# A change to a kernel

A Trainium2 kernel in Tile. Each change is traced through the code before it is run; then its result is given, and at the end why.

## The inputs

From the reference program:

~~~python
D_MODEL = 1024
BATCH = 1
SEQ = 512
DEPTH = 1
N_HEADS = 8
HEAD_DIM = 64
N_KV = 2
GQA = N_HEADS // N_KV
CMP_BLOCK = 32
CMP_STRIDE = 16
SLC_BLOCK = 64
N_SLC = 16
WINDOW = 512
Q_BLOCK = 128
SLC_Q_BLOCK = 64
FORCE_SCORE = 1e4
SCALE = 1.0 / math.sqrt(HEAD_DIM)
CONV_WIDTH = D_MODEL
CONV_K = 3
D_FF = 4 * D_MODEL
EPS = 1e-6
NEG_INF = -1e30
QW = N_HEADS * HEAD_DIM
KVW = N_KV * HEAD_DIM
SPLITS = (QW, KVW, KVW, KVW, KVW, KVW, KVW, 3 * N_HEADS,
          CONV_WIDTH, CONV_WIDTH, CONV_WIDTH, D_MODEL, D_MODEL)
PROJ_WIDTH = sum(SPLITS)
SPLIT_POINTS = tuple(int(v) for v in np.cumsum(SPLITS)[:-1])
kernel_name = "hybrid_nsa_shortconv_gated_block"
_drawn_inputs = setup_inputs
def setup_inputs(seed: int = 0) -> dict:
    key = jax.random.key(seed)
    ks = jax.random.split(key, 16)
    nrm = jax.random.normal
    L = DEPTH
    return {
        "x": nrm(ks[0], (BATCH, SEQ, D_MODEL), jnp.float32),
        "norm1_g": 1.0 + 0.1 * nrm(ks[1], (L, D_MODEL), jnp.float32),
        "w_in": nrm(ks[2], (L, D_MODEL, PROJ_WIDTH), jnp.float32) * D_MODEL ** -0.5,
        "q_norm_g": 1.0 + 0.1 * nrm(ks[3], (L, HEAD_DIM), jnp.float32),
        "k_norm_g": 1.0 + 0.1 * nrm(ks[4], (L, 3, HEAD_DIM), jnp.float32),
        "cmp_pos_k": 0.1 * nrm(ks[5], (L, CMP_BLOCK, HEAD_DIM), jnp.float32),
        "cmp_pos_v": 0.1 * nrm(ks[6], (L, CMP_BLOCK, HEAD_DIM), jnp.float32),
        "w_cmp_k": nrm(ks[7], (L, CMP_BLOCK * HEAD_DIM, HEAD_DIM), jnp.float32) * (CMP_BLOCK * HEAD_DIM) ** -0.5,
        "w_cmp_v": nrm(ks[8], (L, CMP_BLOCK * HEAD_DIM, HEAD_DIM), jnp.float32) * (CMP_BLOCK * HEAD_DIM) ** -0.5,
        "conv_w": nrm(ks[9], (L, CONV_K, CONV_WIDTH), jnp.float32) * CONV_K ** -0.5,
        "w_branch_a": nrm(ks[10], (L, QW, D_MODEL), jnp.float32) * QW ** -0.5,
        "w_branch_b": nrm(ks[11], (L, CONV_WIDTH, D_MODEL), jnp.float32) * CONV_WIDTH ** -0.5,
        "w_out": nrm(ks[12], (L, D_MODEL, D_MODEL), jnp.float32) * D_MODEL ** -0.5,
        "norm2_g": 1.0 + 0.1 * nrm(ks[13], (L, D_MODEL), jnp.float32),
        "w_up": nrm(ks[14], (L, D_MODEL, D_FF), jnp.float32) * D_MODEL ** -0.5,
        "w_down": nrm(ks[15], (L, D_FF, D_MODEL), jnp.float32) * D_FF ** -0.5,
    }
def setup_inputs(seed=0):
    import zlib
    import numpy as np
    out = dict(_drawn_inputs(seed))
    spreads = {}
    factors = {'q_norm_g': 3.747, 'k_norm_g': 4.887, 'cmp_pos_k': 8.0}
    for name, (base, spread) in spreads.items():
        noise = np.random.default_rng([zlib.crc32(name.encode()), seed]).standard_normal(out[name].shape)
        drawn = base * np.exp(spread * noise) if base else spread * noise
        out[name] = __import__('jax').numpy.asarray(drawn.astype(out[name].dtype))
    for name, factor in factors.items():
        out[name] = (out[name] * factor).astype(out[name].dtype)
    return out
~~~

## The kernel

This version passes the check below. Parts that the changes do not touch are left out, as marked.

~~~python
from contextlib import ExitStack
import concourse.bass as bass
import concourse.tile as tile
from concourse import mybir
F32 = mybir.dt.float32
F32R = mybir.dt.float32r
AF = mybir.ActivationFunctionType
ALU = mybir.AluOpType
AX = mybir.AxisListType
PSUM = bass.MemoryType.PSUM
P = 128
S = 512
DM = 1024
NH = 8
HD = 64
NT = S // P
NKO = DM // P
NFF = 4 * DM // P
EPS = 1e-6
NEG = -1.0e30
WMAX = 1024
Q0, KC0, VC0, KS0, VS0, KW0, VW0, G0 = 0, 512, 640, 768, 896, 1024, 1152, 1280
CB0, CC0, CX0, GA0, GB0 = 1304, 2328, 3352, 4376, 5400
C_POSK, C_POSV, C_GQ, C_GK, C_CW = 0, 16, 32, 33, 36
C_QS, C_SL, C_DD, C_DR, C_DC, C_MK, C_ID = 60, 68, 76, 588, 1100, 1228, 1356
C_G1 = C_ID + P
C_ALL = C_G1 + NKO
class Weights:
    def __init__(self, nc, raw, hl, flat, plan):
        self.nc, self.raw, self.hl, self.flat = nc, raw, hl, flat
        self.plan = plan
        self.at = 0
        self.loaded = {}
        self.parts = {}
        self.nl = 0
        self.wide = 1 << 30
        self.home = {}
        self.depth = 2
        self.step = 0
        self.ns = 0
    def dram(self, n):
        src = self.flat[self.at : self.at + P * n].rearrange("(p n) -> p n", p=P)
        self.at += P * n
        return src
    def load_to(self, i):
        while self.nl <= min(i, len(self.plan) - 1):
            e = self.plan[self.nl]
            n = e.shape[1]
            t = self.raw.tile([P, WMAX], F32, name="w_raw", tag="w_raw")
            for v in [slice(0, 512), slice(512, n)] if self.nl == 0 else [slice(0, n)]:
                self.nc.sync.dma_start(t[:, v], e[:, v])
            self.loaded[self.nl] = t[:, :n]
            self.nl += 1
    def split_step(self):
        nc, k = self.nc, self.ns
        if k >= len(self.plan):
            return
        if self.step == 0:
            self.load_to(k)
            pool = self.home.get(k, self.hl)
            hi = pool.tile([P, WMAX], F32R, name="w_hi", tag="w_hi")
            lo = pool.tile([P, WMAX], F32R, name="w_lo", tag="w_lo")
            self.parts[k] = (hi, lo)
        hi, lo = self.parts[k]
        t = self.loaded[k]
        n = t.shape[1]
        if k >= self.wide:
            v = slice(0, n)
        else:
            v = slice(0, n // 2) if self.step < 2 else slice(n // 2, n)
        if self.step % 2 == 0:
            nc.scalar.activation(hi[:, v], t[:, v], AF.Copy)
        else:
            nc.vector.tensor_tensor(lo[:, v], t[:, v], hi[:, v].bitcast(F32), ALU.subtract)
        self.step = (self.step + 1) % (2 if k >= self.wide else 4)
        if self.step == 0:
            self.loaded.pop(k)
            self.ns += 1
            self.load_to(self.ns + self.depth)
    def split_to(self, i):
        while self.ns <= min(i, len(self.plan) - 1):
            self.split_step()
    def get(self, i):
        self.split_to(i)
        return self.parts[i]
def layer(tc, flat, sizes, x, cst, wck, wcv, g2, out):
    nc = tc.nc
    top = ExitStack()
    def pool(name, bufs=1, psum=False, side=None, dram=False):
        kw = dict(name=name, bufs=bufs, reuse_waits="tile")
        if psum:
            kw["space"] = PSUM
        if dram:
            kw["space"] = bass.MemoryType.DRAM
        if side:
            kw["side"] = side
        es = ExitStack()
        p = es.enter_context(tc.tile_pool(**kw))
        return p, es.close
    top.enter_context(tc.manual_schedule())
    cp, close_cp = pool("cp")
    wraw, close_wraw = pool("wraw", 5)
    whl, close_whl = pool("whl", 4)
    xtp, close_xtp = pool("xtp")
    qkv, close_qkv = pool("qkv")
    sp, close_sp = pool("sp", side="right")
    pre, close_pre = pool("pre")
    ps_t, close_ps_t = pool("ps_t", 2, psum=True, side="left")
    ps_tr, close_ps_tr = pool("ps_tr", 2, psum=True, side="left")
    ps_acc, close_ps_acc = pool("ps_acc0", 4, psum=True, side="left")
    W = Weights(nc, wraw, whl, flat, [])
    W.plan = [W.dram(n) for n in sizes]
    dr, close_dr = pool("dr", dram=True)
    sums = []
    W.wide = len(W.plan)
    for g in range(4):
        for what in ("u", "d"):
            b11, b12, b21, b22 = (W.dram(2048) for _ in range(4))
            t1, t2, t3, t4 = t = [
                dr.tile([P, 2048], F32, name=f"t{what}{k + 1}_{g}") for k in range(4)
# ... lines 121 to 123 left out
            def half(c, *ms):
                return [m[:, c * 1024 : (c + 1) * 1024] for m in ms]
            if what == "d":
                for m in (b11, b21, t1, t2, b22, t3, t4):
                    W.plan += half(0, m) + half(1, m)
            elif g:
                for c in range(2):
                    W.plan += half(c, b11, t1, t2, b22, t3, b21, t4)
            else:
                W.plan += half(0, b11, b21) + half(1, b11, b21) + half(0, t1) + half(1, t1) + half(0, t2, b22, t3)
                W.plan += half(1, t2) + half(0, t4) + half(1, t3, b22, t4)
    xs = [sp.tile([P, DM], F32, name=f"x{c}") for c in range(NT)]
    busy = sp.tile([P, 256], mybir.dt.int32, name="busy")
    nc.gpsimd.iota(busy, [[17749, 256]], base=1065353216, channel_multiplier=7001)
    busy = busy.bitcast(F32)
    cs = qkv.tile([P, C_ID], F32, name="cs")
    q_ss = qkv.tile([P, NT, NH], F32, name="q_ss")
    k_ss = qkv.tile([P, NT, 4], F32, name="k_ss")
    gq8 = qkv.tile([P, NH], F32, name="gq8")
    cst_s = qkv.tile([P, NT, NH], F32, name="cst_s")
    nst = qkv.tile([P, 4, 2, NT], F32, name="nst")
    qkv.tile([P, 56], F32, name="even")
    ident_g1 = cp.tile([P, P + NKO], F32, name="ident_g1")
    ident, g1t = ident_g1[:, :P], ident_g1[:, P:]
    warm_eps = cp.tile([P, 2], F32, name="warm_eps")
    warm, eps = warm_eps[:, 0:1], warm_eps[:, 1:2]
    nc.vector.memset(warm, 1.0)
    nc.vector.memset(eps, EPS)
    nc.scalar.activation(warm, warm, AF.Sqrt)
    def load_x(c):
        nc.sync.dma_start(xs[c], x[c * P : (c + 1) * P, :])
    def load_half(c, b):
        v = slice(b * 512, b * 512 + 512)
        nc.sync.dma_start(xs[c][:, v], x[c * P : (c + 1) * P, v])
    load_half(0, 0)
    nc.scalar.dma_start(ident_g1, cst[:, C_ID:])
    nc.scalar.dma_start(k_ss[:16, 1, 0:1], W.plan[0].rearrange("(a b) n -> a b n", a=16)[:, 0, 0:1])
    load_half(1, 0)
    W.load_to(1)
    load_half(0, 1)
    load_half(1, 1)
    W.load_to(3)
    wck_t = pre.tile([P, 16, HD], F32, name="wck_t")
    wcv_t = pre.tile([P, 16, HD], F32, name="wcv_t")
    junk = sp.tile([P, DM], F32, name="junk")
    tx = sp.tile([P, DM], F32, name="tx")
    st2 = k_ss[:, 0, 0:2]
    st1 = cp.tile([P, NT], F32, name="st1")
    xh = xtp.tile([P, NKO, S], F32R, name="xh")
    xl = xtp.tile([P, NKO, S], F32R, name="xl")
    def rms_scale(dst, ss, n):
        nc.scalar.activation(dst, ss, AF.Sqrt, scale=1.0 / n, bias=eps[: dst.shape[0]])
        nc.vector.reciprocal(dst, dst)
    idle = ps_acc.tile([P, 512], F32, name="acc", tag="acc")
    for _ in range(3):
        nc.tensor.matmul(idle[:, :256], busy[:, :P], busy, start=True, stop=True)
    g1p = [ps_t.tile([P, 512], F32, name="g1p", tag="acc") for _ in range(2)]
    def norm_half(c, b):
        v = slice(b * 512, b * 512 + 512)
        nc.vector.scalar_tensor_tensor(
            xs[c][:, v], xs[c][:, v], st1[:, c : c + 1], g1p[b], op0=ALU.mult, op1=ALU.mult
        )
    def square(c):
        nc.scalar.activation(junk, xs[c], AF.Square, accum_out=st1[:, c : c + 1])
    def scale_rows(c):
        for b in range(2):
            norm_half(c, b)
    first = [ps_acc.tile([P, 4, P], F32, name="acc", tag="acc") for _ in range(2)]
    second = [ps_tr.tile([P, 4, P], F32, name="ptr", tag="tr") for _ in range(2)]
    raw = (first, second)
    def half_square(c, b):
        v = slice(b * 512, b * 512 + 512)
        nc.scalar.activation(junk[:, v], xs[c][:, v], AF.Square, accum_out=(st1, st2)[b][:, c : c + 1])
    def half_scale(c, b):
        v = slice(b * 512, b * 512 + 512)
        nc.vector.tensor_tensor((xs[0], tx)[c][:, v], xs[c][:, v], g1p[b], ALU.mult)
    def half_turn(c, b):
        src = xs[c] if b == 0 else (xs[0], tx)[c]
        for k in range(4):
            ko = 4 * b + k
            nc.tensor.transpose(raw[c][b][:, k, :], src[:, ko * P : (ko + 1) * P], ident)
    def raw_parts(c, kp):
        t = slice(c * P, (c + 1) * P)
        for ko in (2 * kp, 2 * kp + 1):
            nc.scalar.activation(xh[:, ko, t], raw[c][0][:, ko, :], AF.Copy, scale=g1t[:, ko : ko + 1])
        for ko in (2 * kp + 1, 2 * kp):
            nc.vector.scalar_tensor_tensor(
                xl[:, ko, t], raw[c][0][:, ko, :], g1t[:, ko : ko + 1], xh[:, ko, t].bitcast(F32),
                op0=ALU.mult, op1=ALU.subtract,
            )
    def part(c, b, src):
        return xh[:, 4 * b : 4 * b + 4, c * P : (c + 1) * P], xl[:, 4 * b : 4 * b + 4, c * P : (c + 1) * P], src[b]
    def high(c, b, src):
        h, _, m = part(c, b, src)
        nc.scalar.activation(h, m, AF.Copy)
    def low(c, b, src):
        h, l, m = part(c, b, src)
        nc.vector.tensor_tensor(l, m, h.bitcast(F32), ALU.subtract)
    def parts(c, src):
        for b in range(2):
            high(c, b, src)
            low(c, b, src)
    def blocks(m):
        return [m[:, b * 512 : b * 512 + 512].rearrange("p (k t) -> p k t", t=P) for b in range(2)]
    def transposed(src):
        pts = []
        for b in range(2):
            pt = ps_tr.tile([P, 4, P], F32, name="ptr", tag="tr")
            for k in range(4):
                ko = 4 * b + k
                nc.tensor.transpose(pt[:, k, :], src[:, ko * P : (ko + 1) * P], ident)
            pts.append(pt)
        return pts
    def scale_blocks(c, dst, src):
        row = busy[:, c * P : (c + 1) * P]
        for k in range(4):
            nc.vector.scalar_tensor_tensor(
                dst[0][:, k, :], src[0][:, k, :], g1t[:, k : k + 1], row, op0=ALU.mult, op1=ALU.mult
            )
        nc.vector.tensor_tensor(dst[1], src[1], row.unsqueeze(1).to_broadcast([P, 4, P]), ALU.mult)
    def mm3(ps, a, b, start, stop, **kw):
        nc.tensor.matmul(ps, a[0], b[0], start=start, stop=False, **kw)
        nc.tensor.matmul(ps, a[0], b[1], start=False, stop=False, **kw)
        nc.tensor.matmul(ps, a[1], b[0], start=False, stop=stop, **kw)
    q_sb = pre.tile([P, NT, 512], F32, name="q_sb")
    sq = pre.tile([P, 512], F32, name="sq")
    for c in range(2):
        half_square(c, 0)
        half_turn(c, 0)
    for ko in range(NKO):
        o = ko % 4 * P
        nc.tensor.transpose(
            g1p[ko // 4][:, o : o + P], g1t[:, ko : ko + 1].to_broadcast([P, P]), ident
        )
    for c in range(2):
        raw_parts(c, 0)
    W.split_to(0)
    for c in range(2):
        raw_parts(c, 1)
    load_x(2)
    load_x(3)
    nc.sync.dma_start(cs, cst[:, :C_ID])
    nc.sync.dma_start(wck_t, wck.rearrange("p (l e) -> p l e", e=HD))
    nc.sync.dma_start(wcv_t, wcv.rearrange("p (l e) -> p l e", e=HD))
    W.split_to(1)
    def xpart(ko, c):
        t = slice(c * P, (c + 1) * P)
        return xh[:, ko, t], xl[:, ko, t]
    q_ps = {}
    def q_product(c, ko, order=((0, 0), (0, 1), (1, 0))):
        if c not in q_ps:
            q_ps[c] = ps_acc.tile([P, 512], F32, name="acc", tag="acc")
        hl = W.get(ko // 2)
        w = slice(ko % 2 * 512, ko % 2 * 512 + 512)
        x2 = xpart(ko, c)
        for i, j in order:
            nc.tensor.matmul(
                q_ps[c], x2[i], hl[j][:, w],
                start=ko == 0 and (i, j) == (0, 0), stop=ko == NKO - 1 and (i, j) == order[-1],
            )
    late = ((0, 0), (1, 0), (0, 1))
    def q_products(c, kp):
        for ko in (2 * kp, 2 * kp + 1):
            q_product(c, ko)
    def q_finish(c):
        ps = q_ps[c]
        r = 1.0 if c > 1 else st1[:, c : c + 1]
        nc.scalar.activation(q_sb[:, c, :], ps, AF.Copy, scale=r)
        nc.scalar.activation(sq, ps, AF.Square, scale=r)
        nc.vector.tensor_reduce(
            q_ss[:, c, :], sq.rearrange("p (h d) -> p h d", d=HD), AX.X, ALU.add
        )
    for ko in range(2):
        for c in range(2):
            q_product(c, ko, late[:2])
        for c in range(2):
            q_product(c, ko, late[2:])
    for c in range(2):
        half_square(c, 1)
    nc.gpsimd.tensor_tensor(st1[:, 0:2], st1[:, 0:2], st2, ALU.add)
    for c in range(2):
        half_scale(c, 1)
    q_product(0, 2, late)
    q_product(0, 3, late)
    q_product(1, 2)
    for c in range(2):
        half_turn(c, 1)
    q_product(1, 3)
    W.split_to(2)
    for c in range(2):
        high(c, 1, raw[c])
        low(c, 1, raw[c])
    W.split_to(3)
    q_products(0, 2)
    square(2)
    rms_scale(st1[:, 0:3], st1[:, 0:3], DM)
    scale_rows(2)
    for dst, src in zip(blocks(tx), second):
        nc.scalar.activation(dst, src, AF.Copy)
    q_products(1, 2)
    q_product(0, 6)
    pt = ps_tr.tile([P, 4, P], F32, name="ptr", tag="tr")
    for c in range(2):
        nc.tensor.transpose(pt[:, c, :], st1[:, c : c + 1].to_broadcast([P, P]), ident)
    nc.scalar.activation(busy, pt[:, 0:2, :].rearrange("p c t -> p (c t)"), AF.Copy)
    scale_blocks(0, blocks(xs[0]), first)
    square(3)
    rms_scale(st1[:, 3:4], st1[:, 3:4], DM)
    q_product(0, 7)
    parts(2, transposed(xs[2]))
    scale_rows(3)
    q_finish(0)
    q_products(1, 3)
    q_finish(1)
    q_products(2, 0)
    parts(0, blocks(xs[0]))
    q_products(2, 1)
    parts(3, transposed(xs[3]))
    scale_blocks(1, blocks(tx), blocks(tx))
    parts(1, blocks(tx))
    for c, kp in ((2, 2), (2, 3), (3, 0), (3, 1), (3, 2), (3, 3)):
        q_products(c, kp)
        if c == 3 and kp < 3:
            W.split_to(4 + kp)
        if kp == 3:
            q_finish(c)
    rms_scale(q_ss, q_ss, HD)
    for c in range(NT):
        v = q_sb[:, c, :].rearrange("p (h d) -> p h d", d=HD)
        (nc.gpsimd if c % 2 else nc.vector).tensor_tensor(
            v, v, q_ss[:, c, :].unsqueeze(2).to_broadcast([P, NH, HD]), ALU.mult
        )
    close_sp()
    W.depth = 4
    zp, close_zp = pool("zp", side="right")
    cvp, close_cvp = pool("cvp", 2, side="right")
    def sums_late(u):
        for (k, m), (k2, m2) in zip(((4, 0), (6, 1), (5, 2), (7, 3)), ((4, 1), (6, 2), (5, 4), (7, 5))):
            for h in u:
                nc.scalar.dma_start(h[k], h[m])
                nc.gpsimd.dma_start(h[k2], h[m2], accum_op=ALU.add)
                yield
    def sums_by_dma(sets):
        for u in sets:
            for k, m in ((4, 0), (6, 1), (5, 2), (7, 3)):
                for h in u:
                    nc.sync.dma_start(h[k], h[m])
                    yield
            for k, m in ((4, 1), (6, 2), (5, 4), (7, 5)):
                for h in u:
                    nc.gpsimd.dma_start(h[k], h[m], accum_op=ALU.add)
                    yield
    def sums_by_dve(sets, bufs):
        jobs = [h for u in sets for h in u] + [None]
        move = nc.sync.dma_start
        def add(a, b):
            nc.vector.tensor_tensor(a, a, b, ALU.add)
# ... lines 381 to 383 left out
        for i, j in enumerate(jobs[:-1]):
# ... lines 385 to 388 left out
            ):
                if a:
                    f(*a)
                elif jobs[i + 1]:
                    move(bufs[1 - i % 2][f], jobs[i + 1][f])
                yield
    bg = [iter(()), 1.0, 0.0]
    each = [0.7]
    def background(steps, pace):
        for _ in bg[0]:
            pass
        bg[:] = steps, pace, 0.0
    def tick(us):
        bg[2] += us
        while bg[2] >= bg[1]:
            bg[2] -= bg[1]
            next(bg[0], None)
# ... lines 406 to 409 left out
    def later(k, fn):
        due.append((pos[0] + k, fn))
    def slot(us=None):
        pos[0] += 1
        tick(each[0] if us is None else us)
        for d in [d for d in due if d[0] <= pos[0]]:
            due.remove(d)
            d[1]()
        if items and items[0][0] <= pos[0]:
            items.pop(0)[1]()
    def drain():
        while items or due:
            slot(0)
    def tile_t(ci, rhs, nko, psp, tag="acc"):
        ps = psp.tile([P, S], F32, name="acc", tag=tag)
        tile_t_into(ps, ci, rhs, nko)
        return ps
    def tile_t_into(ps, ci, rhs, nko, n0=0, n1=S, ahead=2):
        hi, lo = W.get(ci)
        for ko in range(nko):
            w = slice(ko * P, (ko + 1) * P)
            mm3(
                ps[:, n0:n1],
                (hi[:, w], lo[:, w]),
                (rhs[0][:, ko, n0:n1], rhs[1][:, ko, n0:n1]),
                ko == 0,
                ko == nko - 1,
            )
            if W.ns <= ci + ahead and ko % 2 == 0:
                W.split_step()
            slot()
        W.split_to(ci + ahead)
    KAB = {}
    for nm in ("ka", "kb", "va", "vb"):
        KAB[nm] = pre.tile([P, 8, 2, 32], F32, name=nm)
        if nm[1] == "b":
            nc.gpsimd.memset(KAB[nm][:, :, :, 31:32], 0.0)
    def cmp_rows(ps, nm, cpos):
        k = 0
        for half, ab in enumerate("ab"):
            dst = KAB[nm + ab]
            n = 32 - half
            for g in range(2):
                for par in range(2):
                    o = slice(par * HD, (par + 1) * HD)
                    src = ps[g * HD : (g + 1) * HD, :].rearrange(
                        "d (c l two) -> d two l c", two=2, l=8
# ... lines 457 to 462 left out
    ci = 4
    ps = tile_t(ci, (xh, xl), NKO, ps_t)
    ci += 1
    cmp_rows(ps, "k", C_POSK)
    kn = pre.tile([P, NT, 4, 2, HD], F32, name="kn")
    gates = cp.tile([P, NT, 24], F32, name="gates")
    V = qkv.tile([P, NT, 4, 2, HD], F32R, name="V")
    KS1 = [qkv.tile([P, 2 * S], F32R, name=f"KS1_{i}") for i in range(2)]
    KS2 = [qkv.tile([P, 2 * S], F32R, name=f"KS2_{i}") for i in range(2)]
    QS = [qkv.tile([P, S], F32R, name=f"QS_{h}") for h in range(NH)]
    nc.vector.tensor_scalar(
        gq8, cs[:, C_QS : C_QS + NH], cs[:, C_GQ : C_GQ + 1], None, op0=ALU.mult
    )
    def q_item(hp):
        pt = ps_tr.tile([P, 4, P], F32, name="ptr", tag="tr")
        for c in range(NT):
            nc.tensor.transpose(pt[:, c, :], q_sb[:, c, hp * P : (hp + 1) * P], ident)
        flat_pt = pt.rearrange("p c t -> p (c t)")
        both = []
        for e in range(2):
            h = 2 * hp + e
            a, b = slice(e * HD, (e + 1) * HD), slice((1 - e) * HD, (2 - e) * HD)
            both.append((h, a, b, gq8[a, h : h + 1]))
        for h, a, _, sc in both:
            nc.scalar.activation(QS[h][a, :], flat_pt[a, :], AF.Copy, scale=sc)
        for h, a, b, sc in both:
            nc.vector.scalar_tensor_tensor(
                QS[h][b, :], flat_pt[a, :], sc, QS[h][a, :].bitcast(F32),
                op0=ALU.mult, op1=ALU.subtract,
            )
    def k_item(i):
        br, g = i // 2, i % 2
        pt = ps_tr.tile([P, 4, P], F32, name="ptr", tag="tr")
        for c in range(NT):
            nc.tensor.transpose(
                pt[:, c if br else NT - 1 - c, :],
                kn[:, c, i, :, :].rearrange("p a d -> p (a d)"),
                ident,
# ... lines 501 to 503 left out
        k1, k2 = (t[g][:, br * S : (br + 1) * S] for t in (KS1, KS2))
        nc.scalar.activation(k1, flat_pt, AF.Copy, scale=sc)
        nc.vector.scalar_tensor_tensor(
            k2, flat_pt, sc, k1.bitcast(F32), op0=ALU.mult, op1=ALU.subtract
        )
    kcn = pre.tile([64, 2, HD], F32, name="kcn")
    vcn = pre.tile([64, 2, HD], F32R, name="vcn")
    kc_ss = pre.tile([64, 1], F32, name="kc_ss")
    KC = qkv.tile([P, 2, 2, 32], F32R, name="KC")
    VC = qkv.tile([P, 2, 2, HD], F32R, name="VC")
    nc.gpsimd.memset(VC.bitcast(F32), 0.0)
    def compress(ps, nm, w):
        for l in range(16):
            src = KAB[nm + "ab"[l // 8]][:, l % 8, :, :].rearrange("p g c -> p (g c)")
            nc.tensor.matmul(ps, src, w[:, l, :], start=(l == 0), stop=(l == 15))
    def cmp_k():
        ps = ps_tr.tile([P, S], F32, name="ptr", tag="tr")
        compress(ps[:64, :HD], "k", wck_t)
        nc.scalar.activation(kcn[:, 0, :], ps[:64, :HD], AF.Square, accum_out=kc_ss)
        rms_scale(kc_ss, kc_ss, HD)
        for a in range(2):
            nc.vector.tensor_scalar(kcn[:, a, :], ps[:64, :HD], kc_ss, None, op0=ALU.mult)
    def cmp_v():
        ps = ps_tr.tile([P, S], F32, name="ptr", tag="tr")
        compress(ps[:64, :HD], "v", wcv_t)
        nc.scalar.activation(vcn[:, 0, :], ps[:64, :HD], AF.Copy)
        nc.vector.tensor_tensor(
            vcn[:, 1, :], ps[:64, :HD], vcn[:, 0, :].bitcast(F32), ALU.subtract
        )
        for g in range(2):
            src = vcn[32 * g : 32 * g + 32, :, :].bitcast(F32)
            nc.scalar.activation(VC[32 * g : 32 * g + 32, g, :, :], src, AF.Copy)
            nc.vector.tensor_copy(VC[64 + 32 * g : 96 + 32 * g, g, 0, :], src[:, 0, :])
    def cmp_kt():
        pt = ps_tr.tile([P, 4, P], F32, name="ptr", tag="tr")
        nc.tensor.transpose(pt[:, 0, :64], kcn.rearrange("p a d -> p (a d)"), ident[:64, :64])
        sc = cs[:, C_GK : C_GK + 1]
        src = pt[:, 0, :64].rearrange("p (g c) -> p g c", g=2)
        nc.scalar.activation(KC[:, :, 0, :], src, AF.Copy, scale=sc)
        nc.vector.scalar_tensor_tensor(
            KC[:, :, 1, :], src, sc, KC[:, :, 0, :].bitcast(F32), op0=ALU.mult, op1=ALU.subtract
        )
    def kv_gemm(ci):
        acc = [ps_acc.tile([P, 512], F32, name="acc", tag="acc") for _ in range(NT)]
        for kp in range(4):
            hi, lo = W.get(ci + kp)
            W.split_to(ci + kp + 2)
            for k in range(2):
                ko = 2 * kp + k
                w = slice(k * 268, (k + 1) * 268)
                for c in range(NT):
                    mm3(acc[c][:, :268], xpart(ko, c), (hi[:, w], lo[:, w]), ko == 0, ko == NKO - 1)
                slot(1.45)
        return acc
# ... lines 558 to 564 left out
    for c in range(NT):
        kraw = acc[c][:, :256].rearrange("p (b d) -> p b d", d=HD)
        nc.scalar.activation(sq[:, :256], acc[c][:, :256], AF.Square)
        nc.scalar.activation(kn[:, c, :, 0, :], kraw, AF.Copy)
        nc.scalar.activation(gates[:, c, 0:12], acc[c][:, 256:268], AF.Copy)
        nc.vector.tensor_reduce(
            k_ss[:, c, :], sq[:, :256].rearrange("p (b d) -> p b d", d=HD), AX.X, ALU.add
        )
    rms_scale(k_ss, k_ss, HD)
    for c in range(NT):
        r = k_ss[:, c, :].unsqueeze(2).to_broadcast([P, 4, HD])
        nc.vector.tensor_tensor(kn[:, c, :, 1, :], kn[:, c, :, 0, :], r, ALU.mult)
        nc.gpsimd.tensor_tensor(kn[:, c, :, 0, :], kn[:, c, :, 0, :], r, ALU.mult)
    ps = tile_t(ci, (xh, xl), NKO, ps_t)
    ci += 1
    cmp_rows(ps, "v", C_POSV)
# ... lines 581 to 588 left out
    for c in range(NT):
        vraw = acc[c][:, :256].rearrange("p (b d) -> p b d", d=HD)
        nc.scalar.activation(gates[:, c, 12:24], acc[c][:, 256:268], AF.Copy)
        nc.scalar.activation(V[:, c, :, 0, :], vraw, AF.Copy)
        nc.vector.tensor_tensor(
            V[:, c, :, 1, :], vraw, V[:, c, :, 0, :].bitcast(F32), ALU.subtract
# ... lines 595 to 597 left out
    close_pre()
    ps_sc, close_ps_sc = pool("ps_sc", 3, psum=True, side="left")
    ps_pv, close_ps_pv = pool("ps_pv", 1, psum=True, side="left")
    ap, close_ap = pool("att")
    pcs = [ap.tile([P, NH, 32], F32, name=f"pc{c}") for c in range(NT)]
    pct = [ap.tile([P, S], F32R, name=f"pct{r}") for r in range(4)]
    pbuf = [
        [ap.tile([P, P * (c + 1)], F32, name=f"p{b}_{c}") for c in range(1, NT)] for b in range(2)
    ]
    p0buf = [ap.tile([P, P], F32, name=f"pz{b}") for b in range(4)]
    def p_of(u, c):
        return pbuf[u % 2][c - 1] if c else p0buf[u % 4]
    ptb = [[ap.tile([P, 1408], F32R, name=f"pt{b}{i}") for i in range(2)] for b in range(2)]
    for t in ptb[0] + ptb[1]:
        nc.gpsimd.memset(t[:, 0:P].bitcast(F32), 0.0)
    nc.scalar.activation(gates, gates, AF.Exp, scale=-1.0)
    nc.vector.tensor_scalar(gates, gates, 1.0, None, op0=ALU.add)
    def cmp_scores(c):
        t = slice(c * P, (c + 1) * P)
        ps = ps_sc.tile([P, NH, 2, 32], F32, name="scc", tag="sc")
        for h in range(NH):
            g = h // 4
            nc.tensor.matmul(
                ps[:, 2 * (h % 4) + g, :, :], QS[h][:, t], KC[:, g, :, :].rearrange("p a c -> p (a c)"),
                start=True, stop=True,
            )
        pc = pcs[c]
# ... lines 625 to 631 left out
        nc.vector.tensor_reduce(s, pc, AX.X, ALU.max)
        nc.gpsimd.tensor_tensor(pc, pc, sb, ALU.subtract)
        nc.gpsimd.tensor_tensor(pc, pc, sl, ALU.mult)
        def second():
            nc.scalar.activation(pc, pc, AF.Exp)
            nc.gpsimd.tensor_tensor(pc, pc, mk, ALU.mult)
        def third():
            nc.vector.tensor_reduce(s, pc, AX.X, ALU.add)
            s_ = s.rearrange("p (r g) -> p r g", g=2)
            gt = gates[:, c, 0:NH].rearrange("p (g r) -> p r g", g=2)
            nc.vector.scalar_tensor_tensor(s_, s_, 1.0e-30, gt, op0=ALU.max, op1=ALU.mult)
            nc.vector.reciprocal(s, s)
            nc.gpsimd.tensor_tensor(pc, pc, sb, ALU.mult)
        later(3, second)
        later(6, third)
    def cmp_pt(k):
        pt = ps_tr.tile([P, 4, P], F32, name="ptr", tag="tr")
        for c in range(NT):
            nc.tensor.transpose(
                pt[:, c, :],
                pcs[c][:, 4 * k : 4 * k + 4, :].rearrange("p r c -> p (r c)"),
# ... lines 653 to 656 left out
        for src, to in both:
            nc.scalar.activation(to[:64], src, AF.Copy)
        for src, to in both:
            nc.vector.tensor_tensor(to[64:], src, to[:64].bitcast(F32), ALU.subtract)
    units = [(h, br) for h in range(NH) for br in range(2)]
    oT = zp.tile([P, 4, S], F32, name="oT")
    pv_now = [None]
    def u_scores(u, c):
        h, br = units[u]
        n = P * (c + 1)
        a, b = (S - n, S + P) if c == 0 else (S, S + n) if br else (S - n, S)
        t = slice(c * P, (c + 1) * P)
        ps = ps_sc.tile([P, S], F32, name="sc", tag="sc")
        for k, ks in enumerate((KS1, KS2)):
            nc.tensor.matmul(
                ps[:, : b - a], QS[h][:, t], ks[h // 4][:, a:b], start=k == 0, stop=k == 1
            )
        def soft(v, src):
            p = p_of(v, c)
            mn, sm = (nst[:, v % 4, k, c : c + 1] for k in range(2))
            dd = C_DD + S - n if c == 0 or units[v][1] else C_DR
            nc.vector.tensor_tensor_reduce(
                p, src, cs[:, dd : dd + n], -(2.0 ** -(h + 1)), 3.0e38,
                op0=ALU.add, op1=ALU.min, accum_out=mn,
            )
            later(1, lambda: nc.scalar.activation(
                p, p, AF.Exp, scale=-1.0, bias=mn, accum_out=sm
            ))
        if c == 0:
            for k in range(2):
                soft(u + k, ps[:, k * P : (k + 1) * P])
        else:
            soft(u, ps[:, :n])
        def norm(c0):
            r = nst[:, u % 4, 1, c0 : c0 + 2]
            nc.vector.scalar_tensor_tensor(
                r, r, 1.0e-30, gates[:, c0 : c0 + 2, (br + 1) * NH + h], op0=ALU.max, op1=ALU.mult
            )
            nc.vector.reciprocal(r, r)
            for k in (c0 + 1, c0):
                nc.gpsimd.tensor_scalar(
                    p_of(u, k), p_of(u, k), nst[:, u % 4, 1, k : k + 1], 1.0,
                    op0=ALU.mult, op1=ALU.mult,
                )
        if c == 2 or c == br:
            later(3, lambda: norm(2 if c == 2 else 0))
    PT_AT = {3: 128, 2: 256, 1: 512, 0: 896}
    def u_trans(u, grp):
        br = units[u][1]
        pth, ptl = ptb[u % 2]
        pt = ps_tr.tile([P, S], F32, name="ptu", tag="tr")
        n = 0
        for j in grp:
            for c in range(j, NT):
                k = j if br else c - j
                nc.tensor.transpose(
                    pt[:, n : n + P], p_of(u, c)[:, k * P : (k + 1) * P], ident
                )
                n += P
        at = slice(PT_AT[grp[0]], PT_AT[grp[0]] + n)
        nc.scalar.activation(pth[:, at], pt[:, :n], AF.Copy)
        later(1, lambda: nc.vector.tensor_tensor(
            ptl[:, at], pt[:, :n], pth[:, at].bitcast(F32), ALU.subtract
        ))
    def u_pv(u, js):
# ... lines 722 to 724 left out
        if br == 0 and js[0] == 0:
            pv_now[0] = ps_pv.tile([P, S], F32, name="pv", tag="pv")
        pv = pv_now[0]
        for j in js:
            at, q0 = (0, 256) if j == 3 else (PT_AT[j], j * P)
            w = S - q0
            v = V[:, j, br * 2 + g, :, :].rearrange("p a d -> p (a d)")
            nc.tensor.matmul(
                pv[:, q0:], v, pth[:, at : at + w], start=(br == 0 and j == 0), stop=False
            )
            nc.tensor.matmul(
                pv[:HD, q0:], v[:, :HD], ptl[:, at : at + w], start=False, stop=False
            )
    def u_fin(u):
        h = units[u][0]
        g, r = h // 4, h % 4
        pv = pv_now[0]
        v = VC[:, g, :, :].rearrange("p a d -> p (a d)")
        nc.tensor.matmul(pv, v, pct[r], start=False, stop=True)
        o = oT[(h % 2) * HD : (h % 2 + 1) * HD, h // 2, :]
        nc.scalar.activation(o, pv[HD:, :], AF.Copy)
        nc.vector.tensor_tensor(o, pv[:HD, :], o, ALU.add)
    nu = len(units)
    seq, ends = [], []
    CMP_AT = [(0, 1), (0, 3), (1, 3), (2, 3)]
    for u in range(nu + 2):
        s = [lambda c=c, u=u: u_scores(u, c) for c in (3, 2, 1, 0)[: 4 - u % 2]] if u < nu else []
        t, f = [], []
        if 1 <= u <= nu:
# ... lines 754 to 769 left out
    def together(fs):
        return lambda: [f() for f in fs]
    step = (3 * NKO * NKO - 14) / len(seq)
    lo, hi = ends[4], ends[nu - 1]
    parts = [(i, [f]) for i, f in enumerate(seq[:lo])]
    parts += [(min(i + 1, hi - 1), seq[i : min(i + 3, hi)]) for i in range(lo, hi, 3)]
    parts += [(i, [f]) for i, f in enumerate(seq) if i >= hi]
    items.extend((pos[0] + 5 + int(i * step), together(fs)) for i, fs in parts)
    each[0] = 1.07
    z = zp.tile([P, NKO, S], F32, name="z")
    us = [cvp.tile([P, S + 2], F32, name=f"u{b}", bufs=1) for b in range(2)]
    for u in us:
        nc.gpsimd.memset(u[:, 0:2], 0.0)
    for j in range(NKO):
        u = us[j % 2]
        cw = [cs[:, C_CW + 3 * j + k : C_CW + 3 * j + k + 1] for k in range(3)]
        y = cvp.tile([P, S], F32, name="y", tag="y", bufs=1)
        ps_c = tile_t(ci, (xh, xl), NKO, ps_t)
        later(1, lambda y=y, ps=ps_c: nc.scalar.activation(y, ps, AF.Copy))
        ps_x = tile_t(ci + 1, (xh, xl), NKO, ps_t)
        def conv_u(u=u, y=y, ps=ps_x, cw=cw):
            nc.vector.tensor_tensor(u[:, 2:], ps, y, ALU.mult)
            nc.gpsimd.tensor_scalar(y, u[:, 2:], cw[2], 1.0, op0=ALU.mult, op1=ALU.mult)
        def conv_y(k, u=u, y=y, cw=cw):
            nc.vector.scalar_tensor_tensor(
                y, u[:, k : k + S], cw[k], y, op0=ALU.mult, op1=ALU.add
            )
        later(1, conv_u)
        later(4, lambda f=conv_y: f(1))
        later(6, lambda f=conv_y: f(0))
        ps_b = tile_t(ci + 2, (xh, xl), NKO, ps_t)
        later(1, lambda j=j, y=y, ps=ps_b: nc.vector.tensor_tensor(z[:, j, :], ps, y, ALU.mult))
        ci += 3
    drain()
# ... lines 804 to 807 left out
    zh = bp.tile([P, NKO, S], F32R, name="zh")
    zl = bp.tile([P, NKO, S], F32R, name="zl")
    oh = bp.tile([P, 4, S], F32R, name="oh")
    ol = bp.tile([P, 4, S], F32R, name="ol")
    mp, close_mp = pool("mp", side="right")
    mh = mp.tile([P, NKO, S], F32R, name="mh")
    ml = mp.tile([P, NKO, S], F32R, name="ml")
    mp.tile([P, 88], F32, name="even")
    bgp, close_bgp = pool("bgp", side="right")
    gp, close_gp = pool("gp", 2)
    def split(hi, lo, src):
        nc.scalar.activation(hi, src, AF.Copy)
        nc.vector.tensor_tensor(lo, src, hi.bitcast(F32), ALU.subtract)
    for n in range(NKO):
        sg = []
        for i in range(2):
            ps = tile_t(ci, (xh, xl), NKO, ps_t)
            s = gp.tile([P, S], F32, name=f"sg{i}", tag=f"sg{i}")
            nc.scalar.activation(s, ps, AF.Sigmoid)
            sg.append(s)
            ci += 1
            if n == 0 and i == 0:
                for k in range(4):
                    split(oh[:, k, :], ol[:, k, :], oT[:, k, :])
            if n == 0 and i == 1:
                for k in range(NKO):
                    split(zh[:, k, :], zl[:, k, :], z[:, k, :])
        ps = tile_t(ci, (oh, ol), 4, ps_t)
        nc.vector.tensor_tensor(sg[0], ps, sg[0], ALU.mult)
        ps = tile_t(ci + 1, (zh, zl), NKO, ps_t)
        nc.vector.tensor_tensor(sg[1], ps, sg[1], ALU.mult)
        nc.vector.tensor_tensor(sg[0], sg[0], sg[1], ALU.add)
        split(mh[:, n, :], ml[:, n, :], sg[0])
        ci += 2
        if n == 0:
            r = [t[:, k : k + 2, :].rearrange("p a t -> p (a t)") for t, k in
                 ((z, 0), (z, 2), (z, 4), (z, 6), (oT, 0), (oT, 2))]
            r += [bgp.tile([P, 1024], F32, name=f"bg{k}") for k in range(2)]
# ... lines 846 to 849 left out
    NP = 4
    hp_, close_hp = pool("hp")
    hp_.tile([P, 8], F32, name="apart")
    hA = [hp_.tile([P, 3, 4, 256], F32R, name=f"hA{i}") for i in range(2)]
    hp_.tile([P, 120], F32, name="even")
    x1 = [hp_.tile([P, DM], F32, name=f"x1_{c}") for c in range(NT)]
    np_, close_np = pool("np")
    ht = np_.tile([P, 4, 4, 256], F32, name="ht")
    g2b = np_.tile([P, DM], F32, name="g2b")
    hn = [np_.tile([P, DM], F32, name=f"hn{b}") for b in range(2)]
    wo, close_wo = pool("wo", 2)
    W.home = {ci + 6: wo, ci + 7: wo}
    st2 = cp.tile([P, NT, 2], F32, name="st2")
    for c in range(NT):
        nc.scalar.dma_start(x1[c], x[c * P : (c + 1) * P, :])
    nc.scalar.dma_start(g2b, g2.partition_broadcast(P))
    ps_acc, close_ps_acc = pool("ps_acc3", 4, psum=True, side="left")
    def part(t, ko, c):
        s = slice(c * P, (c + 1) * P)
        return t[0][:, ko, s], t[1][:, ko, s]
    def res_add(c, nh, ps, o=0, n=512):
        v = x1[c][:, nh * 512 + o : nh * 512 + o + n]
        nc.vector.tensor_tensor(v, ps, v, ALU.add)
        return v
    def tok_gemm(ci, act, after, tok_outer, mid=None):
        if not tok_outer:
            acc = [ps_acc.tile([P, 512], F32, name="acc", tag="acc") for _ in range(NT)]
            for kp in range(4):
                hi, lo = W.get(ci + kp)
                W.split_to(ci + kp + 2)
                for k in range(2):
                    ko = 2 * kp + k
# ... lines 882 to 888 left out
        else:
            for c in range(NT):
                ps = ps_acc.tile([P, 512], F32, name="acc", tag="acc")
# ... lines 892 to 905 left out
    def o_first(c, ps):
        v = res_add(c, 0, ps)
        nc.scalar.activation(hn[c % 2][:, :512], v, AF.Square, accum_out=st2[:, c, 0:1])
    def o_second(c, ps):
        v = res_add(c, 1, ps)
        nc.scalar.activation(hn[c % 2][:, 512:], v, AF.Square, accum_out=st2[:, c, 1:2])
        if c == NT - 1:
            h_sum(S3, 0, 2, ALU.subtract, slice(0, P))
        r, r2 = st2[:, c, 0:1], st2[:, c, 1:2]
        nc.vector.tensor_scalar(r2, r2, 1.0 / DM, EPS, op0=ALU.mult, op1=ALU.add)
        nc.scalar.activation(r, r, AF.Sqrt, scale=1.0 / DM, bias=r2)
        nc.vector.reciprocal(r, r)
        nc.vector.scalar_tensor_tensor(hn[c % 2], x1[c], r, g2b, op0=ALU.mult, op1=ALU.mult)
    def h_chunk(c):
        th, o = c // 2, c % 2 * P
        o = slice(o, o + P)
        for kk in range(2):
            pt = ps_tr.tile([P, 4, P], F32, name="ptr", tag="tr")
# ... lines 924 to 935 left out
    HT = {S2: 0, S4: 1, S3: 2, S1: 3}
    def h_sum(s_, i, j, op, o=slice(0, 256)):
        nc.vector.tensor_tensor(ht[:, HT[s_], :, o], ht[:, i, :, o], ht[:, j, :, o], op)
    def h_parts(s_, o=slice(0, 256)):
        hi, lo = (t[:, HT[s_], :, o] for t in hS)
        nc.scalar.activation(hi, ht[:, HT[s_], :, o], AF.Copy)
        nc.vector.tensor_tensor(lo, ht[:, HT[s_], :, o], hi.bitcast(F32), ALU.subtract)
    tok_gemm(ci, (mh, ml), o_first, False)
    def o_mid(c):
        h_chunk(c)
        if c == 2:
            h_sum(S1, 2, 3, ALU.subtract, slice(0, P))
# ... lines 948 to 954 left out
    hS = [hs_.tile([P, 4, 4, 256], F32R, name=f"hS{i}") for i in range(2)]
    hs_.tile([P, 80], F32, name="even")
    gp2, close_gp2 = pool("gp2", side="right")
    def h_of(s_, kp):
        if s_ < S3:
            return [t[:, s_, kp, :] for t in hA]
        return [t[:, HT[s_], kp, :] for t in hS]
    act, close_up = [], None
    def open_act():
        nonlocal close_up
        close_np()
        up, close_up = pool("up")
        act.extend(up.tile([P, NP, 7, 256], F32R, name=f"u{i}") for i in "hl")
    class Quad:
        def __init__(self, q):
            self.q = q
            self.y, self.x = (
                ps_acc.tile([P, 2, 256], F32, name="uacc", tag="acc") for _ in range(2)
            )
            self.t = {}
# ... lines 975 to 987 left out
        def keep(self, nm, ps):
            self.t[nm] = gp2.tile([P, 2, 256], F32, name=nm, tag=nm, bufs=1 + (nm == "p5"))
            nc.scalar.activation(self.t[nm], ps, AF.Copy)
        def dst(self, i, v):
            q = 2 * (self.q % 2)
            return act[i][:, q : q + 2, v, :]
        def square(self, d):
            if self.q < 2:
                nc.scalar.activation(d, d, AF.Relu)
                nc.scalar.activation(d, d, AF.Square)
                return
            nc.vector.scalar_tensor_tensor(d, d, 0.0, d, op0=ALU.max, op1=ALU.mult)
        def high(self, v, src):
            nc.scalar.activation(self.dst(0, v), src, AF.Copy)
        def low(self, v, src):
            nc.vector.tensor_tensor(
                self.dst(1, v), src, self.dst(0, v).bitcast(F32), ALU.subtract
            )
        def block(self, v, d, a, b, op, k=0, sq=2):
            nc.vector.tensor_tensor(d, a, b, op)
            later(sq, lambda: self.square(d))
            later(4 + k, lambda: self.high(v, d))
            later(6 + k, lambda: self.low(v, d))
        def p1(self):
            self.mm(self.y, A11, True)
            self.keep("p1", self.y)
        def p2(self, k=0, sq=2):
            self.mm(self.x, A12, True)
            self.a11 = gp2.tile([P, 2, 256], F32, name="a11", tag="a11", bufs=2)
            self.block(A11, self.a11, self.x, self.t["p1"], ALU.add, k, sq)
        def p5(self):
            self.z = ps_t.tile([P, 2, 256], F32, name="uz", tag="acc")
            self.mm(self.z, S1, True)
            self.keep("p5", self.z)
        def p6(self):
            self.mm(self.y, S2, False)
            self.keep("u2", self.y)
        def p3(self):
            self.mm(self.z, S4, False)
            self.G = gp2.tile([P, 2, 6, 256], F32, name="G", tag="G")
            k = 8 if self.q == 0 else 0
            self.block(A12, self.g(A12), self.z, self.t["u2"], ALU.subtract, k, 2 + k // 2)
        def p7(self):
            self.mm(self.y, S3, False)
            self.a22 = gp2.tile([P, 2, 256], F32, name="a22", tag="a22")
            self.block(A22, self.a22, self.t["p5"], self.y, ALU.subtract)
# ... lines 1034 to 1043 left out
            def sum_(d, a, b, op):
                nc.vector.tensor_tensor(self.g(d), a, b, op)
            def parts(k, a, b=None):
                v = slice(a, (b or a) + 1)
                src = self.G[:, :, v.start - 1 : v.stop - 1, :]
                later(k, lambda: self.high(v, src))
                later(k + 2, lambda: self.low(v, src))
# ... lines 1051 to 1067 left out
        def g(self, v):
            return self.G[:, :, v - 1, :]
# ... lines 1070 to 1099 left out
    def st_down(ci, last):
        def two(psp, tag):
            return [psp.tile([P, 512], F32, name="dacc", tag=tag) for _ in range(2)]
        each[0] = 0.68
        x, z, y = two(ps_acc, "acc"), two(ps_acc, "acc"), two(ps_tr, "tr")
        def add(c, nh, ps, op, done=False, o=0, n=512):
            v = x1[c][:, nh * 512 + o : nh * 512 + o + n]
            nc.vector.tensor_tensor(v, v, ps[:, o : o + n], op)
            if last and done:
                o += nh * 512
                nc.sync.dma_start(out[c * P : (c + 1) * P, o : o + n], v)
# ... lines 1111 to 1132 left out
            def after(j, o=0, n=512):
                for h, nh, op, done in reads:
                    add(h + j, nh, ps[j], op, done, o, n)
# ... lines 1136 to 1163 left out
    def add(m):
        k, n = m.shape
        out.append(np.ascontiguousarray(m.reshape(k // P, P, n).transpose(1, 0, 2)).reshape(P, -1))
    def cols(w, c0, n=P):
        return w[:, c0 : c0 + n]
    for kp in range(4):
# ... lines 1170 to 1173 left out
        for kp in range(4):
# ... lines 1175 to 1184 left out
        for kp in range(4):
# ... lines 1186 to 1216 left out
    return qs, sl, dd, dr, dc, mk, np.eye(P, dtype=f)
def kernel(**inputs):
# ... lines 1219 to 1225 left out
    def pos(m):
        return m.reshape(16, 2, HD).transpose(1, 2, 0).reshape(P, 16)
    def wc(m):
        return np.ascontiguousarray(m.reshape(16, P, HD).transpose(1, 0, 2)).reshape(P, 16 * HD)
    gq = np.tile(a["q_norm_g"][0], 2).reshape(P, 1)
    gk = np.tile(a["k_norm_g"][0].T, (2, 1))
# ... lines 1232 to 1245 left out
    t = {k: nc.dram_tensor(k, v.shape, F32, kind="ExternalInput").ap() for k, v in arrays.items()}
    out = nc.dram_tensor("y_out", (S, DM), F32, kind="ExternalOutput").ap()
# ... lines 1248 to 1252 left out
~~~

## The check

Each version is built for the chip and then run in the instruction-level simulator with its race detector on. The run must end, and the outputs must be finite and agree with the reference within bounds. A version can fail by a data race, a semaphore race, a deadlock, NaN or inf, wrong values, a read of memory that it has not written, or a refusal by the build. The simulator fills memory that was never written with NaN and refuses most reads of bytes that still belong to an earlier tile. Tile gives a tile its slot at its first write; tiles of one tag take their slots in the order in which the code first writes them, while other ready work may be reordered; a deadlock over slots is found when the kernel is built. The race detector takes semaphore waits and drains, with what follows from them, as order. Queue order serves between TensorE's matmuls and transposes, except in the row-tile case below; on another engine it does not order a compute instruction's write after an earlier compute instruction's read, whatever the distance. It also counts as data races, when nothing orders them, two engines on one PSUM bank and 32-partition quadrant, reads included; two matmuls from different row tiles of one tiling mode into one bank and quadrant; and two Pool instructions in which different Q7 cores both read or both write the same 16 partitions, the cores being counted from each operand's start partition. A wait on an engine's compute instruction covers its earlier compute instructions. Most reads of SBUF or PSUM bytes last written under another tensor's name are refused, padding included.

## Change 1, to the kernel above

~~~diff
--- before.py
+++ after.py
@@ -175,8 +175,8 @@
         nc.scalar.activation(dst, ss, AF.Sqrt, scale=1.0 / n, bias=eps[: dst.shape[0]])
         nc.vector.reciprocal(dst, dst)
     idle = ps_acc.tile([P, 512], F32, name="acc", tag="acc")
-    for _ in range(3):
-        nc.tensor.matmul(idle[:, :256], busy[:, :P], busy, start=True, stop=True)
+    for n in (256, 256, 192):
+        nc.tensor.matmul(idle[:, :n], busy[:, :P], busy[:, :n], start=True, stop=True)
     g1p = [ps_t.tile([P, 512], F32, name="g1p", tag="acc") for _ in range(2)]
     def norm_half(c, b):
         v = slice(b * 512, b * 512 + 512)
@@ -202,10 +202,16 @@
         for k in range(4):
             ko = 4 * b + k
             nc.tensor.transpose(raw[c][b][:, k, :], src[:, ko * P : (ko + 1) * P], ident)
-    def raw_parts(c, kp):
+    def raw_high(c, kp):
         t = slice(c * P, (c + 1) * P)
         for ko in (2 * kp, 2 * kp + 1):
-            nc.scalar.activation(xh[:, ko, t], raw[c][0][:, ko, :], AF.Copy, scale=g1t[:, ko : ko + 1])
+            g = g1t[:, ko : ko + 1]
+            if kp == 0:
+                nc.scalar.activation(xh[:, ko, t], raw[c][0][:, ko, :], AF.Copy, scale=g)
+            else:
+                nc.gpsimd.tensor_scalar(xh[:, ko, t], raw[c][0][:, ko, :], g, 1.0, op0=ALU.mult, op1=ALU.mult)
+    def raw_low(c, kp):
+        t = slice(c * P, (c + 1) * P)
         for ko in (2 * kp + 1, 2 * kp):
             nc.vector.scalar_tensor_tensor(
                 xl[:, ko, t], raw[c][0][:, ko, :], g1t[:, ko : ko + 1], xh[:, ko, t].bitcast(F32),
@@ -247,19 +253,23 @@
         nc.tensor.matmul(ps, a[1], b[0], start=False, stop=stop, **kw)
     q_sb = pre.tile([P, NT, 512], F32, name="q_sb")
     sq = pre.tile([P, 512], F32, name="sq")
+    half_square(0, 0)
     for c in range(2):
-        half_square(c, 0)
         half_turn(c, 0)
-    for ko in range(NKO):
+    for ko in (4, 5, 6, 7, 0, 1, 2, 3):
         o = ko % 4 * P
         nc.tensor.transpose(
             g1p[ko // 4][:, o : o + P], g1t[:, ko : ko + 1].to_broadcast([P, P]), ident
         )
     for c in range(2):
-        raw_parts(c, 0)
+        raw_high(c, 0)
+        raw_low(c, 0)
+    nc.gpsimd.tensor_copy(k_ss[:, 2, 0:1], xl[:, 0, P : P + 1].bitcast(F32))
     W.split_to(0)
+    half_square(1, 0)
     for c in range(2):
-        raw_parts(c, 1)
+        raw_high(c, 1)
+        raw_low(c, 1)
     load_x(2)
     load_x(3)
     nc.sync.dma_start(cs, cst[:, :C_ID])
@@ -309,12 +319,16 @@
     for c in range(2):
         half_turn(c, 1)
     q_product(1, 3)
-    W.split_to(2)
-    for c in range(2):
-        high(c, 1, raw[c])
-        low(c, 1, raw[c])
+    for _ in range(3):
+        W.split_step()
+    high(0, 1, first)
+    low(0, 1, first)
+    W.split_step()
+    high(1, 1, second)
+    low(1, 1, second)
     W.split_to(3)
-    q_products(0, 2)
+    q_product(0, 4)
+    q_product(0, 5, late)
     square(2)
     rms_scale(st1[:, 0:3], st1[:, 0:3], DM)
     scale_rows(2)
~~~

### Trace

1. The hunks, in order.
 - Hunk 1, the idle matmuls: the widths become 256, 256, 192. It touches `idle` (tag "acc" of `ps_acc`, one bank) and `busy` in SBUF.
 - Hunk 2: `raw_parts(c, kp)` becomes `raw_high` and `raw_low`. For `kp == 0` the high part stays on ScalarE. For `kp == 1` it moves to `nc.gpsimd.tensor_scalar`, reading `raw[c][0][:, ko, :]` and writing `xh[:, ko, t]`, ko 2 and 3.
 - Hunk 3: `half_square(0, 0)` comes first and `half_square(1, 0)` moves after `W.split_to(0)`. The `g1p` transposes run in the order 4..7, 0..3. A `nc.gpsimd.tensor_copy` from `xl[:, 0, P : P + 1]` into `k_ss[:, 2, 0:1]` is added.
 - Hunk 4: `W.split_to(2)` becomes three split steps, the parts of c = 0, one split step, then the parts of c = 1. `q_products(0, 2)` becomes `q_product(0, 4)` and `q_product(0, 5, late)`.

2. Hunk 1. `idle` is [P, 512] F32, 2 KiB, one bank. The slices `idle[:, :256]` and `idle[:, :192]` lie in it. `busy` is [P, 256] after its bitcast, so `busy[:, :192]` is in bounds and was written by the iota. Each matmul has start=True and stop=True, so none depends on older bits, and no printed line reads `idle`. Three TensorE writes to one bank from the same full-height tile are in queue order. Nothing arises here.

3. Hunk 2, kp = 0. The calls `raw_high(0, 0)`, `raw_low(0, 0)`, `raw_high(1, 0)`, `raw_low(1, 0)` run the same instructions as the old `raw_parts(0, 0)` and `raw_parts(1, 0)`: ScalarE for ko 0, 1, then VectorE for ko 1, 0. `g = g1t[:, ko : ko + 1]` is a [P, 1] SBUF column of `ident_g1`. This half is unchanged.

4. Hunk 2, kp = 1. The question is where `raw[c][0]` lives. `raw = (first, second)`, and `first = [ps_acc.tile([P, 4, P], F32, name="acc", tag="acc") for _ in range(2)]`, with `second` built from `ps_tr`. Both pools are opened with `psum=True`: `pool("ps_tr", 2, psum=True, side="left")` and `pool("ps_acc0", 4, psum=True, side="left")`, and `pool` sets `kw["space"] = PSUM`. So `raw[0][0]` is `first[0]` and `raw[1][0]` is `second[0]`, both PSUM tiles that the TensorE transposes of `half_turn` write.

5. The trips of the second loop, after `half_square(1, 0)`:
 - c = 0: `raw_high(0, 1)` runs ko = 2, then ko = 3. Each takes the else branch, `nc.gpsimd.tensor_scalar(xh[:, ko, t], raw[c][0][:, ko, :], g, 1.0, op0=ALU.mult, op1=ALU.mult)`. Its input is `first[0][:, 2, :]`, then `first[0][:, 3, :]`: 128 partitions by 128 floats of PSUM.
 - c = 1: the same for `second[0][:, 2, :]` and `second[0][:, 3, :]`.
 Four instructions in all have a PSUM source on GpSimd. The call names the engine outright as `nc.gpsimd`, so no engine picker can route it elsewhere.

6. Is that operand legal? The Trainium skill's page on PSUM (PSUM — Partial Sum Buffer) says GpSimd has neither a read nor a write port to PSUM, and that a GpSimd operation with a PSUM operand fails the back end's verifier. No SBUF copy stands between: the tile handed over is the one the transposes wrote. Elsewhere the printed kernel gives GpSimd only SBUF tensors, for instance `nc.gpsimd.tensor_scalar(y, u[:, 2:], cw[2], ...)`, where `y` and `u` come from `cvp`, a pool without `psum=True`. So these four instructions are refused at the build, on every schedule.

7. Could the branch be dead? `raw_high(c, 1)` is called in `for c in range(2)` after `half_square(1, 0)`, with the literal 1, so `kp == 0` is false. The loops are plain Python and are fully unrolled, so the instructions are emitted.

8. Hunk 3, the squares. `half_square(1, 0)` writes `junk[:, 0:512]` and `st1[:, 1:2]`. Its first reader comes later: `nc.gpsimd.tensor_tensor(st1[:, 0:2], st1[:, 0:2], st2, ALU.add)`. The input `xs[1][:, 0:512]` comes from `load_half(1, 0)` and the first change to xs is `half_scale(c, 1)`, later in the code and on the other columns of `xs[0]`. Tile tracks these as data dependencies.

9. Hunk 3, `g1p`. `g1p[ko // 4]` with ko 4 first writes `g1p[1]` before `g1p[0]`. Both have tag "acc" in `ps_t` with 2 slots, and neither slot has an earlier user in the printed lines, so swapping the first writes costs no wait. Each quarter `o = ko % 4 * P` is still written once: 4..7 fill 0, 128, 256, 384 of `g1p[1]`, and 0..3 those of `g1p[0]`.

10. Hunk 3, the copy. `xl[:, 0, P : P + 1]` is token column 128, ko 0, which belongs to c = 1 (`t` = 128..255). `raw_low(1, 0)` wrote it just before with ko = 0, so it is initialised under that name. `k_ss` is [P, NT, 4], so `[:, 2, 0:1]` is in bounds. The overlap with `st2 = k_ss[:, 0, 0:2]` is none, since that is row 0, and the later `tensor_reduce` into `k_ss[:, c, :]` overwrites row 2. Both operands are SBUF and legal for Pool.

11. Hunk 4, the splits. After `W.split_to(1)` ns = 2 and step = 0; `q_product` up to ko = 3 calls `W.get(1)`, which adds nothing. Three `W.split_step()` calls bring step to 3: high of half 0, low of half 0, high of half 1. The fourth performs the low of half 1, and ns becomes 3. `W.split_to(3)` then completes entry 3. The total matches the former `split_to(2)`. `high(0, 1, first)` equals `high(0, 1, raw[0])`, and `second` equals `raw[1]`, so the operands are the same tiles.

12. Hunk 4, the products. `q_product(0, 4)` has start false and stop false. `q_product(0, 5, late)` runs the same three terms in another order, with stop only at ko = 7. The sum is the same up to rounding. `W.get(2)` is ready.

13. Weighing. The space, tile order, weights and arithmetic changes close. The one fault is the four Pool instructions whose input is PSUM (steps 4 to 7). It is certain and is met while the kernel is being built, before any simulated instruction or race check. The forecast is that the build refuses the version.

Verdict before the run: the build refuses it (chance of passing: 2 in 100).

### Result

The version was refused by the build.

~~~text
ValueError: I-206 (InstTensorScalarPtr): ins[0], tensor 'acc_167', is in PSUM, which the Pool engine (nc.gpsimd) cannot read or write, and the compiler refuses it. Issue this instruction on nc.vector or nc.scalar, or give it a tensor in SBUF
  line 1263, in kernel: layer(tc, t["w_flat"], sizes, t["x_in"], t["cst"], t["wck"], t["wcv"], t["g2"], out)
  line 271, in layer: raw_high(c, 1)
  line 212, in raw_high: nc.gpsimd.tensor_scalar(xh[:, ko, t], raw[c][0][:, ko, :], g, 1.0, op0=ALU.mult, op1=ALU.mult)
~~~

## Trying a fix

Steps 4 to 6 found this. The message's Pool input 'acc_167' fits `first[0]`, name "acc", read by `raw_high(0, 1)`; `second[0]` would be refused too. A repair needs an engine that reads PSUM; VectorE also keeps the kp = 1 highs off ScalarE.

~~~diff
--- before.py
+++ after.py
@@ -210,5 +210,5 @@
                 nc.scalar.activation(xh[:, ko, t], raw[c][0][:, ko, :], AF.Copy, scale=g)
             else:
-                nc.gpsimd.tensor_scalar(xh[:, ko, t], raw[c][0][:, ko, :], g, 1.0, op0=ALU.mult, op1=ALU.mult)
+                nc.vector.tensor_scalar(xh[:, ko, t], raw[c][0][:, ko, :], g, None, op0=ALU.mult)
     def raw_low(c, kp):
         t = slice(c * P, (c + 1) * P)
~~~

VectorE reads one PSUM tensor and one SBUF scalar column, and `raw_low` already writes F32R from that engine, so all four refused instructions become legal. The product by `g` is unchanged and the low part still subtracts the stored high part. No tile or slot is added. What remains is a second fault that the refusal hid, for instance around the small Pool copy or the new split order; both trace clean. Chance of passing: 93 in 100.

The patched version passed the check.

The run confirms that no other refusal, race or wrong value lay behind the first fault; the patched version was not run on a chip. The patch cures the fault: the `kp == 1` highs stay off ScalarE. It gives up Pool as their engine, so they now share VectorE with `raw_low`. The message refuses one instruction, I-206, and the same rule forbids the other three. The next to be refused would be the one on `first[0]` at ko = 3, and only after it the two on `second[0]`. The other hunks passed together, and none was tested alone.

## Why change 1 failed

The deciding rule is that GpSimd can neither read nor write PSUM. The build's message states it, and so does the Trainium skill's page "PSUM — Partial Sum Buffer". Before the change, `raw_parts` made these high parts with `nc.scalar.activation`, and ScalarE may read PSUM, so no Pool instruction took the tiles of `first` or `second`.

On a chip. The build refuses this version, so no program exists and nothing reaches a chip.

The trace in hindsight. The forecast was right, and by the real cause. Steps 4 to 7, which decide the case, hold in their placing of `raw[c][0]`, their count of four instructions and their check that the branch is reached.

One phrase is too wide, in step 6: "gives GpSimd only SBUF tensors". That is true of the printed Pool compute instructions, but `nc.gpsimd.dma_start(h[k2], h[m2], accum_op=ALU.add)` takes tensors that are likely the DRAM tiles of `dr`. The verdict does not rest on it.

The refusal alone settled only the operand's legality. The patched version keeps hunks 1, 3 and 4 as they were and passed, which agrees with steps 2 and 8 to 12. No second fault showed.

To carry over. When a change moves an instruction to `nc.gpsimd`, follow each operand back to the pool that made its tile, through lists such as `raw`, and check that none was opened with `psum=True`.
